# A change to a kernel

A Trainium2 kernel in raw Bass. Each change is traced through the code before it is run; then its result is given, and at the end why.

## The inputs

From the reference program:

~~~python
D_MODEL = 1024
BATCH = 1
SEQ = 128
DEPTH = 2
DEC_BATCH = 1
DEC_SEQ = 256
PAST_LEN = 128
GRID_W = 64
A_WIDTH = D_MODEL // 4
B_WIDTH = D_MODEL // 4
C_WIDTH = D_MODEL // 2
MIX_WIDTH = A_WIDTH + B_WIDTH + C_WIDTH
N_HEADS_ATTN = 8
HEAD_DIM = C_WIDTH // N_HEADS_ATTN
POOL_WINDOWS = (2, 4, 8, 16)
N_POOL_GROUPS = 4
POOL_GROUP_C = B_WIDTH // N_POOL_GROUPS
NA_ROWS_MAX = 8
NA_COLS = 16
NA_QB = NA_COLS
NA_KB = 2 * NA_COLS
PEER_HEADS = 8
PEER_KEYS = 128
PEER_EXPERTS = PEER_KEYS * PEER_KEYS
PEER_TOPK = 16
PEER_QDIM = 256
PEER_HALF = PEER_QDIM // 2
PEER_CHUNK = 128
IN_COLS = 3 * A_WIDTH + B_WIDTH + 3 * C_WIDTH
IN_SPLITS = [A_WIDTH, 2 * A_WIDTH, 3 * A_WIDTH, 3 * A_WIDTH + B_WIDTH,
             3 * A_WIDTH + B_WIDTH + C_WIDTH, 3 * A_WIDTH + B_WIDTH + 2 * C_WIDTH]
N_MOD = 6
EPS = 1e-6
NEG_INF = -1e30
kernel_name = 'hybrid_conv_pool_natten_peer_diffusion_step'
_drawn_inputs = setup_inputs
def setup_inputs(seed: int = 0) -> dict:
    key = jax.random.key(seed)
    ks = jax.random.split(key, 21)
    nrm = jax.random.normal
    f32 = jnp.float32
    D = D_MODEL
    return {
        'x_prompt': nrm(ks[0], (BATCH, SEQ, D), f32),
        'x_sample': nrm(ks[1], (DEC_BATCH, DEC_SEQ, D), f32),
        'c': nrm(ks[2], (DEC_BATCH, D), f32),
        'cache_k': nrm(ks[3], (DEC_BATCH, DEPTH, N_HEADS_ATTN, PAST_LEN, HEAD_DIM), f32),
        'cache_v': nrm(ks[4], (DEC_BATCH, DEPTH, N_HEADS_ATTN, PAST_LEN, HEAD_DIM), f32),
        'c_ctx': nrm(ks[5], (D,), f32),
        'norm1_g': 1.0 + 0.1 * nrm(ks[6], (DEPTH, D), f32),
        'norm2_g': 1.0 + 0.1 * nrm(ks[7], (DEPTH, D), f32),
        'w_ada': nrm(ks[8], (DEPTH, D, N_MOD * D), f32) * (0.5 * D ** -0.5),
        'b_ada': 0.02 * nrm(ks[9], (DEPTH, N_MOD * D), f32),
        'w_in': nrm(ks[10], (DEPTH, D, IN_COLS), f32) * D ** -0.5,
        'conv_w': nrm(ks[11], (DEPTH, 3, A_WIDTH), f32) * 3 ** -0.5,
        'pool_w': nrm(ks[12], (DEPTH, N_POOL_GROUPS, POOL_GROUP_C, POOL_GROUP_C), f32) * POOL_GROUP_C ** -0.5,
        'pool_scale': 1.0 + 0.1 * nrm(ks[13], (DEPTH, B_WIDTH), f32),
        'rpb': 0.1 * nrm(ks[14], (DEPTH, N_HEADS_ATTN, 2 * NA_ROWS_MAX - 1, 2 * NA_COLS - 1), f32),
        'w_out': nrm(ks[15], (DEPTH, MIX_WIDTH, D), f32) * MIX_WIDTH ** -0.5,
        'peer_wq': nrm(ks[16], (DEPTH, D, PEER_HEADS * PEER_QDIM), f32) * D ** -0.5,
        'peer_subkeys': nrm(ks[17], (DEPTH, PEER_HEADS, 2, PEER_KEYS, PEER_HALF), f32) * PEER_HALF ** -0.5,
        'peer_u': nrm(ks[18], (DEPTH, PEER_EXPERTS, D), f32) * D ** -0.5,
        'peer_v': nrm(ks[19], (DEPTH, PEER_EXPERTS, D), f32) * 0.5,
        'final_g': 1.0 + 0.1 * nrm(ks[20], (D,), f32),
    }
def setup_inputs(seed=0):
    import zlib
    import numpy as np
    out = dict(_drawn_inputs(seed))
    spreads = {}
    factors = {'rpb': 7.575}
    for name, (base, spread) in spreads.items():
        noise = np.random.default_rng([zlib.crc32(name.encode()), seed]).standard_normal(out[name].shape)
        drawn = base * np.exp(spread * noise) if base else spread * noise
        out[name] = __import__('jax').numpy.asarray(drawn.astype(out[name].dtype))
    for name, factor in factors.items():
        out[name] = (out[name] * factor).astype(out[name].dtype)
    return out
~~~

## The kernel

This version passes the check below. Parts that the changes do not touch are left out, as marked.

~~~python
from contextlib import ExitStack
import numpy as np
import concourse.bass as bass
from concourse import mybir
F32 = mybir.dt.float32
F32R = mybir.dt.float32r
U32 = mybir.dt.uint32
BF16 = mybir.dt.bfloat16
ALU = mybir.AluOpType
ACT = mybir.ActivationFunctionType
AX = mybir.AxisListType
P = 128
# ... lines 13 to 17 left out
TB = T // P
# ... lines 19 to 34 left out
PH, TOPK, NK = 8, 16, 128
HP = 2 * PH
# ... lines 37 to 39 left out
NEG = -3.0e38
ROW_ADA, ROW_G1, ROW_G2, ROW_PS, ROW_CONV, ROW_FG, NROWS = 0, 48, 56, 64, 66, 72, 80
SH1, SC1, GT1, SH2, SC2, GT2 = (KC * i for i in range(6))
C_ID, C_ONE, C_IOTA, C_TOK, C_RCNT = 0, 128, 256, 384, 392
NCONST = C_RCNT + 2 * T
N_ADA1, N_ADA2, N_IN, N_OUT, N_WQ = 8, 16, 10, 4, 8
N_MOD = 24
MOD_UNIT = 32
W_IN0 = (N_ADA1, 0)
W_ADA2 = (W_IN0[0] + N_IN, None)
W_OUT0 = (W_ADA2[0] + N_ADA2, N_IN)
W_WQ0 = tuple(n + N_OUT for n in W_OUT0)
W_SK0 = tuple(n + N_WQ for n in W_WQ0)
W_PER = tuple(n + 2 for n in W_SK0)
WR = 4
AR = 4
U_PER = NB // 2
V_PER = 2 * NG
SP_OUT0, SP_WQ0 = 2 * N_IN, 2 * (N_IN + N_OUT)
N_SPLIT = SP_WQ0 + 2 * N_WQ
assert all(n % WR == 0 for n in W_PER) and U_PER % WR == 0 and V_PER % WR == 0
FILLS = (W_PER[0] + U_PER + V_PER) // WR
ADA_TURN = 18
OUT_AHEAD = 21
# ... lines 64 to 71 stand in the diff
LATE_OUT = {0: (), 1: (0,), 2: (1,), 3: (2,), 4: (3, 4)}
# ... lines 73 to 78 stand in the diff
    def __init__(self, nc, ctx, name, per, credit=0):
        self.sem = ctx.enter_context(nc.semaphore(name))
        self.per, self.credit = per, credit
    def at(self, l, k):
        return l * self.per + (self.credit + k)
class Chain:
    def __init__(self, eng, sig, base, per):
        self.eng, self.sem, self.base, self.per, self.n = eng, sig.sem, base, per, 0
    def then(self, ins, passed=None):
        self.n += 1
        ins.then_inc(self.sem, 1)
        self.eng.wait_ge(self.sem, self.base + self.n)
        if passed is not None:
            self.eng.sem_inc(passed.sem, 1)
    def close(self):
        assert self.n == self.per, (self.n, self.per)
def build(nc, x_t, c_t, c_rows, vecs_t, w_ada, w_mod, w_in, w_out, w_q, subkeys_t, u_t, v_t, bias_t, pool_t, ck_t, cv_t, consts,
          y_n, k_t, v_n):
    ctx = ExitStack()
    place = [BASE]
    def at(name, shape, dtype=F32, offset=None):
        size = (2 if dtype == BF16 else 4) * int(np.prod(shape[1:]))
        if offset is None:
            offset = place[0]
            place[0] += -(-size // 32) * 32
        assert offset + size <= nc.sbuf_usable_end, (name, offset + size)
        return nc.alloc_sbuf_tensor_at(name, list(shape), dtype, offset=offset)
# ... lines 106 to 115 left out
    mods = (mods_0, at("mods_next", [P, 6 * KC, 2], offset=silu_at))
    gs = (gs_0, at("gs_next", [P, 2, KC, 2], offset=silu_at + 6 * KC * 2 * 4))
# ... lines 118 to 123 left out
    best = at("best", [P, PH, TOPK])
    best_iu = at("best_iu", [P, PH, TOPK], U32)
    part = at("part", [P, 2, PH, TOPK])
    split_end = place[0]
    gate_hi = at("gate_hi", [P, P], F32R, offset=split_end - 4 * (2 * PH * TOPK + 2 * PH * TOPK))
    gate_lo = at("gate_lo", [P, P], offset=split_end - 4 * (PH * TOPK + 2 * PH * TOPK))
# ... lines 130 to 155 left out
    vT = at("vT", [P, 4, T], offset=pr_at)
# ... lines 157 to 163 left out
    hidden_end = place[0]
    s_sb = at("s_sb", [P, HP, NK])
    s_all = at("s_all", [P, TB - 1, HP, NK])
    picked = at("picked", [P, 3, PH * TOPK])
    gsum = at("gsum", [P, 2, PH])
    one_a = at("one_a", [P, 4, P])
    one_b = at("one_b", [P, 4, P])
    top_s = at("top_s", [P, HP, TOPK])
    place[0] -= 4 * HP * TOPK
    two_b = [at("two_b", [P, 4, 2, P], F32R)]
    two_a = [at("two_a", [P, 4, P], F32R)]
    g_all = at("g_all", [P, NK, P])
    pq = at("pq", [P, HP, T], offset=place[0] - 4 * NK * P)
    h_at = BASE + 4 * C_RCNT + 4 * KC * T
    left = at("left", [P, HP, NK], offset=h_at)
    two_b.append(at("two_b_next", [P, 4, 2, P], F32R, offset=h_at))
    two_a.append(at("two_a_next", [P, 4, P], F32R, offset=h_at + 4 * 8 * P))
    pickT = at("pickT", [P, 3, P], offset=h_at + 4 * HP * NK)
    top_i = at("top_i", [P, HP, TOPK], offset=h_at + 4 * HP * NK + 12 * P)
    top_iu = at("top_iu", [P, HP, TOPK], U32, offset=h_at + 4 * HP * NK + 12 * P + 4 * HP * TOPK)
    place[0] = hidden_end
    v_hi = at("v_hi", [P, 4, 512], F32R)
    v_lo = at("v_lo", [P, 4, 512], F32R)
    w_hi = at("w_hi", [P, 2 * G, T], F32R)
    w_lo = at("w_lo", [P, 2 * G, T], F32R)
    w32 = at("w32", [P, 2, T])
    gate2 = at("gate2", [P, 2, G, T])
    act2 = at("act2", [P, 2, G, T], offset=h_at)
    acc = at("acc", [P, TB, D])
    c_b = at("c_b", [P, 2, D])
    mod_w = at("mod_w", [P, 2, 2, D])
    mod_p = at("mod_p", [P, D])
# ... lines 196 to 201 stand in the diff
    gate_dram = nc.dram_tensor("gate_scratch", (NK, P, T), F32).ap()
    row_dram = nc.dram_tensor("row_scratch", (1, 2 * D), F32).ap()
    act_dram = nc.dram_tensor("act_scratch", (NB, P, T), F32).ap()
    gate_cells = gate_dram.rearrange("a b (t o) -> (a b t) o", o=1)
    ident = cst[:, C_ID:C_ID + P]
    ones = cst[:, C_ONE:C_ONE + P]
    iota = cst[:, C_IOTA:C_IOTA + P]
    token = cst[:, C_TOK:C_TOK + 1]
    def S(name, per, credit=0):
        return Signal(nc, ctx, name, per, credit)
    const_ld = S("const_ld", 0)
    x_ld = S("x_ld", 0)
    c_ld = S("c_ld", 0)
    vec_ld = S("vec_ld", 0)
    silu_rdy = S("silu_rdy", 0)
    zero_rdy = S("zero_rdy", 0)
    w_ld = [S(f"w_ld{i}", 16 * FILLS) for i in range(WR)]
    mix_ld = S("mix_ld", 16)
    w_used = S("w_used", W_PER[0])
    sq_rdy = S("sq_rdy", 2 * KC)
    sum_mm = S("sum_mm", 2)
    var_rdy = S("var_rdy", 2)
    std_rdy = S("std_rdy", 2)
# ... lines 225 to 266 left out
    pq_mm = S("pq_mm", HP)
    pq_mul = S("pq_mul", HP, credit=4)
    pq_evac = S("pq_evac", HP, credit=2)
    sc_mm = S("sc_mm", 4 * TB)
    sc_evac = S("sc_evac", 4 * TB)
    route_ch = S("route_ch", ROUTE_STEPS * TB)
    gexp_in = S("gexp_in", TB)
    gexp_rdy = S("gexp_rdy", TB)
    pk_rdy = S("pk_rdy", GT)
    pk_mm = S("pk_mm", GT)
    pk_evac = S("pk_evac", GT)
    NQ = GT * GATE_STEPS
    one_rdy = S("one_rdy", NQ)
    gq_mm = S("gq_mm", NQ, credit=1)
    gq_evac = S("gq_evac", NQ, credit=1)
    ghi_rdy = S("ghi_rdy", GT)
    glw_rdy = S("glw_rdy", GT)
    hot_rdy = S("hot_rdy", NQ)
    two_rdy = S("two_rdy", NQ)
    tq_mm = S("tq_mm", NQ, credit=2)
    half_rdy = S("half_rdy", NQ)
    tq_evac = S("tq_evac", NQ, credit=2)
    g_st = [S(f"g_st{i}", 16 * GT, credit=16) for i in range(PIECES)]
    nought_rdy = S("nought_rdy", 0)
# ... lines 291 to 296 stand in the diff
    h_mm = S("h_mm", NB, credit=2)
    gelu_rdy = S("gelu_rdy", NB, credit=2)
    act_st = [S(f"act_st{i}", 16 * (NB // AR), credit=16) for i in range(AR)]
    ga_ld = [S(f"ga_ld{i}", 32 * (NG // 2)) for i in range(2)]
    w32_rdy = S("w32_rdy", NB)
    whi_rdy = S("whi_rdy", NB)
    wlo_rdy = S("wlo_rdy", NB)
    NV = 2 * NB
    vhi_rdy = S("vhi_rdy", NV)
    vlo_rdy = S("vlo_rdy", NV, credit=4 * G)
    v_mm = S("v_mm", NV, credit=4)
    ac_evac = S("ac_evac", 2)
    ah_evac = S("ah_evac", 1)
    xa_mm = S("xa_mm", KC)
    xa_evac = S("xa_evac", KC, credit=KC)
    y_st = S("y_st", 0)
    gt_st = S("gt_st", 0)
    fin_ld = S("fin_ld", 0)
    xt_mm = S("xt_mm", 0)
    xt_evac = S("xt_evac", 0)
    og_rdy = S("og_rdy", 0)
    xo2_rdy = S("xo2_rdy", 0)
    oq_rdy = S("oq_rdy", 0)
    ov_rdy = S("ov_rdy", 0)
# ... lines 321 to 333 left out
    pool_passed = S("pool_passed", 0)
# ... lines 335 to 382 left out
    def _(sp):
        for sig in g_st:
            sp.sem_inc(sig.sem, sig.credit)
        for sig in act_st:
            sp.sem_inc(sig.sem, sig.credit)
# ... lines 388 to 391 left out
        for l in range(DEPTH):
# ... lines 393 to 409 left out
            def store_gates(tb, piece):
                keys = slice(piece * (NK // PIECES), (piece + 1) * (NK // PIECES))
                sp.dma_start(gate_dram[keys, :, bass.ds(tb * P, P)].rearrange("a b t -> b a t"), g_all[:, keys]) \
                  .then_inc(g_st[piece].sem, 16)
# ... lines 414 to 418 left out
                for b in range(2):
                    p = 2 * ((s + 1) % 2) + b
                    sp.dma_start(act_dram[i * (2 * WR) + (2 * (s - WR - 1) + b)], act_h[:, p]) \
                      .then_inc(act_st[p].sem, 16)
            def more_u(i, gates_of=None, pieces=(), acts=True):
                for s in range(WR):
                    sp.wait_ge(ulo_rdy.sem, ulo_rdy.at(l, 0) + (i * (2 * WR) + 2 * (s + 1 - WR)))
                    load_u(i * WR + s, s)
                    if acts or s:
                        store_acts(i, s)
                    if s < len(pieces):
                        sp.wait_ge(ulo_rdy.sem, ulo_rdy.at(l, 0) + (i * (2 * WR) + 2 * (s + 1 - WR) + 1))
                        store_gates(gates_of, pieces[s])
            more_u(1, acts=False)
            more_u(2)
            def gates_made(tb):
                sp.wait_ge(gq_evac.sem, gq_evac.at(l, (tb - SCATTERED + 1) * GATE_STEPS))
                sp.sem_inc(sp_passed.sem, 1)
                sp.wait_ge(tq_evac.sem, tq_evac.at(l, (tb - SCATTERED + 1) * GATE_STEPS))
                sp.sem_inc(sp_passed.sem, 1)
            for turn in range(3, NB // 8):
                tb = max((b for b in range(SCATTERED, TB) if GATES_END[b] < turn), default=None)
                pieces = GATE_PIECES.get(turn - GATES_END[tb] - 1, ()) if tb is not None else ()
# ... lines 442 to 449 stand in the diff
                    sp.dma_start(dst[:, buf], src[bass.ds(g * G, G)].rearrange("b e t -> e b t")) \
                      .then_inc(ga_ld[buf].sem, 16)
            def load_v(g, half, slot):
                sp.dma_start(wring[:, slot].rearrange("p k n -> p (k n)"), v_t[l, g, half]).then_inc(w_ld[slot].sem, 16)
            for n in range(WR + 1):
                if n < WR:
                    sp.wait_ge(ulo_rdy.sem, ulo_rdy.at(l, NB + 2 * (n + 1 - WR)))
# ... lines 457 to 462 stand in the diff
                        sp.sem_inc(sp_passed.sem, 1)
                    for sig in act_st:
                        sp.wait_ge(sig.sem, sig.at(l, 16 * (4 * G // AR)))
                        sp.sem_inc(sp_passed.sem, 1)
                    sp.wait_ge(sc_st.sem, sc_st.at(l, 16 * PH * TOPK))
                    sp.sem_inc(sp_passed.sem, 1)
                    load_ga(0, 0)
                    sp.wait_ge(g_st[2].sem, g_st[2].at(l, 16 * GT))
                    sp.sem_inc(sp_passed.sem, 1)
                    load_ga(1, 1)
            def group_loads(g, n, ga=True):
                if ga:
                    sp.wait_ge(w32_rdy.sem, l * NB + (g - 1) * G)
                    load_ga(g, n)
                for half in range(2):
                    slot = 2 * n + half
                    sp.wait_ge(vlo_rdy.sem, l * NV + (g * (2 * G) + (G * (half - 3) + vlo_rdy.credit)))
# ... lines 480 to 485 stand in the diff
            for sig in act_st:
                sp.wait_ge(sig.sem, sig.at(l, 16 * (NB // AR)))
                sp.sem_inc(sp_passed.sem, 1)
            with sp.Fori(2, NG // 2) as i:
                for n in range(2):
                    group_loads(i * 2 + n, n)
        for tb in range(TB):
            for half, done, src in ((0, ya_rdy, x_n), (1, yv_rdy, acc)):
                sp.wait_ge(done.sem, tb + 1)
                sp.dma_start(y_n[tb, :, half * 512:(half + 1) * 512], src[:, tb, half * 512:(half + 1) * 512]).then_inc(y_st.sem, 16)
        sp.wait_ge(y_st.sem, 16 * 2 * TB)
    @block.gpsimd
    def _(pool):
        nc.gpsimd.memset(silu_c[:], 0.0).then_inc(zero_rdy.sem, 1)
        def next_modulation():
            for sig in g_st:
                pool.wait_ge(sig.sem, sig.at(0, 16 * GT))
            for sig in act_st:
                pool.wait_ge(sig.sem, sig.at(0, 16 * (2 * G // AR)))
            pool.dma_start(c_b[:].rearrange("p v k -> p (v k)"), c_rows[:, 0:2 * D].to_broadcast([P, 2 * D])) \
                .then_inc(cb_ld.sem, 16)
            def load_mod(n):
                pool.dma_start(mod_w[:, n % 2].rearrange("p r k -> p (r k)"), w_mod[n]).then_inc(mod_ld[n % 2].sem, 16)
# ... lines 509 to 515 left out
            ch.then(nc.gpsimd.tensor_tensor(mods[1][:], mods[1][:],
                                            vec_all[:, 1, 0:6 * KC].unsqueeze(2).to_broadcast([P, 6 * KC, 2]), ALU.add))
            for which, (scale, gain) in enumerate(((SC1, ROW_G1), (SC2, ROW_G2))):
                last = nc.gpsimd.tensor_scalar(gs[1][:, which], mods[1][:, scale:scale + KC], 1.0, None, ALU.add)
            ch.then(last)
            for which, (scale, gain) in enumerate(((SC1, ROW_G1), (SC2, ROW_G2))):
                last = nc.gpsimd.tensor_tensor(gs[1][:, which], gs[1][:, which],
                                               vec_all[:, 1, gain:gain + KC].unsqueeze(2).to_broadcast([P, KC, 2]),
                                               ALU.mult)
            ch.then(last)
            ch.close()
            pool.sem_inc(next_mods_rdy.sem, 1)
        for l in range(DEPTH):
            pool.wait_ge(xa_evac.sem, xa_evac.at(l, 0))
            pool.sem_inc(pool_passed.sem, 1)
            nc.gpsimd.memset(pool_in[:], 0.0).then_inc(pad_rdy.sem, 1)
            nc.gpsimd.memset(norm_t[:, 2, T:TS], 1.0).then_inc(pad_rdy.sem, 1)
            if l == 0:
                pool.wait_ge(w_used.sem, w_used.at(0, N_ADA1))
                pool.sem_inc(pool_passed.sem, 1)
            pool.dma_start(rcnt[:].rearrange("p b t -> p (b t)"), consts[:, C_RCNT:]).then_inc(mix_ld.sem, 16)
            pool.dma_start(pool_blk[:], pool_t[l]).then_inc(poolw_ld.sem, 16)
            pool.dma_start(bias[:].rearrange("p a h k -> p (a h k)"), bias_t[l]).then_inc(bias_ld.sem, 16)
            pool.dma_start(cKT[:].rearrange("p k m -> p (k m)"), ck_t[l]).then_inc(cache_ld.sem, 16)
            pool.dma_start(cV[:], cv_t[l]).then_inc(cache_ld.sem, 16)
            pool.wait_ge(pj_evac.sem, pj_evac.at(l, 16))
            pool.wait_ge(vt_evac.sem, vt_evac.at(l, 4))
            pool.sem_inc(pool_passed.sem, 1)
            pool.dma_start(v_n[l], vN[:, 0]).then_inc(kv_st.sem, 16)
            pool.dma_start(k_t[l], kT[:, :, 0:TCTX]).then_inc(kv_st.sem, 16)
            pool.wait_ge(kv_st.sem, kv_st.at(l, 32))
            pool.sem_inc(pool_passed.sem, 1)
            if l == 0:
                pool.wait_ge(w_used.sem, w_used.at(0, W_ADA2[0] + N_ADA2))
                nc.gpsimd.memset(nought[:], 0.0).then_inc(nought_rdy.sem, 1)
                pool.wait_ge(nought_rdy.sem, 1)
            for piece in range(PIECES):
                keys = slice(piece * (NK // PIECES), (piece + 1) * (NK // PIECES))
                pool.dma_start(gate_dram[keys, :, 0:P].rearrange("a b t -> b a t"),
                               nought[:].unsqueeze(1).to_broadcast([P, NK // PIECES, P])).then_inc(nought_st.sem, 16)
            pool.wait_ge(nought_st.sem, nought_st.at(l, 16 * PIECES))
            pool.sem_inc(pool_passed.sem, 1)
            pool.wait_ge(sc_rdy.sem, sc_rdy.at(l, 1))
            pool.sem_inc(pool_passed.sem, 1)
            for n in range(PH):
# ... lines 561 to 567 stand in the diff
                next_modulation()
            if l + 1 == DEPTH:
                for v in range(2):
                    pool.dma_start(row_dram[:, v * D:(v + 1) * D].rearrange("a (k p) -> p (a k)", p=P), mods[l][:, GT2:GT2 + KC, v], allow_slow_non_contiguous=True) \
                        .then_inc(gt_st.sem, 16)
                pool.wait_ge(gt_st.sem, 32)
                for sig in g_st:
                    pool.wait_ge(sig.sem, sig.at(l, 16 * GT))
                pool.dma_start(gate_rows[:].rearrange("p v k -> p (v k)"), row_dram.to_broadcast([P, 2 * D])).then_inc(fin_ld.sem, 16)
                pool.dma_start(g_row[:], c_rows[:, 2 * D:3 * D].to_broadcast([P, D])).then_inc(fin_ld.sem, 16)
    @block.tensor
    def _(pe):
        for sig in (gq_mm, tq_mm, h_mm, v_mm):
            pe.sem_inc(sig.sem, sig.credit)
        def sums(N, blocks):
            for k in blocks:
                pe.wait_ge(sq_rdy.sem, N * KC + (k + 1))
                last = nc.tensor.matmul(ps[:, 5, 0:T], ones, h[:, k], start=(k == 0), stop=(k == KC - 1))
                if k == KC - 1:
                    last.then_inc(sum_mm.sem, 1)
        def added_turned(l, k):
            pe.wait_ge(ac_evac.sem, ac_evac.at(l, 1 if k < KC // 2 else 2))
            if k >= KC // 2:
                pe.wait_ge(ah_evac.sem, ah_evac.at(l, 1))
            pe.wait_ge(xa_evac.sem, xa_evac.at(l, k - 1))
            for tb in range(TB):
# ... lines 594 to 602 left out
        for l in range(DEPTH):
# ... lines 604 to 632 left out
            def columns_split(M):
                pe.wait_ge(cl_rdy.sem, cl_rdy.at(l, M + 1))
                if M % 2:
                    pe.sem_inc(w_used.sem, 1)
# ... lines 637 to 749 left out
            def route_scores(tb):
                for n in range(4):
# ... lines 752 to 761 left out
                    if tb == TB - 1 and n % 2:
                        pe.wait_ge(sc_mm.sem, sc_mm.at(l, 4 * tb + n + 1))
                        pe.sem_inc(w_used.sem, 1)
            for tb in range(TB):
                route_scores(tb)
            def hidden_step(jb, s):
                J = l * NB + (jb * 8 + s)
                pe.wait_ge(ulo_rdy.sem, J + 1)
                pe.wait_ge(gelu_rdy.sem, J + 1)
                for k in range(KC):
                    for n, (u, hx) in enumerate(((u_hi, h_lo), (u_hi, h_hi), (u_lo, h_hi))):
                        last = nc.tensor.matmul(ps[:, 6 + s % 2, 0:T], u[:, s % 2, k], hx[:, k, 0:T],
                                                start=(k == 0 and n == 0), stop=(k == KC - 1 and n == 2))
                last.then_inc(h_mm.sem, 1)
            pe.wait_ge(sl_rdy.sem, sl_rdy.at(l, 8))
            pe.sem_inc(pe_passed.sem, 1)
            for tb in range(TB):
                for s in range(LEAD_STEPS[tb] + TOPK_STEPS):
                    hidden_step(TB_AT[tb], s)
# ... lines 781 to 784 left out
                for k in range(3):
                    last = nc.tensor.transpose(ps[:, 2, k * P:(k + 1) * P], picked[:, k], ident)
# ... lines 787 to 804 left out
            def unit_step(i, n, last_units):
# ... lines 806 to 820 left out
                if last_units and l + 1 < DEPTH:
                    for k in {13: (0, 1), 14: (2,)}.get(n, ()):
# ... lines 823 to 828 left out
            pe.sem_inc(pe_passed.sem, 1)
            output_units(pe, unit_step)
    @block.scalar
    def _(act):
        for sig in (pj_evac, vt_evac, exp_rdy, t_evac, o_evac, pq_evac, gq_evac, gelu_rdy):
            act.sem_inc(sig.sem, sig.credit)
        def output_square(half, tb):
            act.wait_ge(xo2_rdy.sem, TB * half + tb + 1)
            nc.scalar.activation(gate2[:, half].rearrange("p g t -> p (g t)")[:, tb * 512:(tb + 1) * 512], acc[:, tb, half * 512:(half + 1) * 512],
                                 ACT.Square, accum_out=fin[:, half, tb:tb + 1]).then_inc(oq_rdy.sem, 1)
# ... lines 839 to 880 left out
        for l in range(DEPTH):
# ... lines 882 to 915 left out
            for m in range(2 * N_IN):
# ... lines 917 to 921 left out
                for i in LATE_OUT.get(m, (m,)):
# ... lines 923 to 927 left out
            for n in range(NU + 2):
# ... lines 929 to 935 left out
                if n < NU:
                    keys = P if unit(n)[1] == 0 else KEYS
                    act.wait_ge(nmax_rdy.sem, nmax_rdy.at(l, n + 1))
                    nc.scalar.activation(pr[:, n % 3, 0:keys], ps[:, s_bank(n), 0:keys], ACT.Exp,
                                         bias=stat[:, n % 3, 1:2], accum_out=stat[:, n % 3, 2:3]) \
# ... lines 941 to 979 left out
            for m in range(HP):
# ... lines 981 to 986 left out
                for i in LATE_OUT.get(m, (m,)):
# ... lines 988 to 990 left out
            def hidden_step(jb, s, split=True, gelu=True):
                J = l * NB + (jb * 8 + s)
                if gelu:
                    p = (s - 1) % AR
                    act.wait_ge(h_mm.sem, J + h_mm.credit)
                    act.wait_ge(act_st[p].sem, act_st[p].at(l, 0) + (jb * (8 // AR) + (s - 1) // AR) * 16)
                    nc.scalar.activation(act_h[:, p], ps[:, 6 + p % 2, 0:T], ACT.Gelu_apprx_tanh) \
                        .then_inc(gelu_rdy.sem, 1)
                if split:
                    slot, b = ((s + 1) // 2) % WR, (s + 1) % 2
                    if b == 0:
                        act.wait_ge(w_ld[slot].sem, (jb + (l * FILLS + W_PER[l] // WR + (s + 1) // 8 + 1)) * 16)
                    act.wait_ge(h_mm.sem, J + h_mm.credit)
                    nc.scalar.copy(u_hi[:, b].rearrange("p k e -> p (k e)"),
                                   wring[:, slot].rearrange("p k n -> p (k n)")[:, b * D:(b + 1) * D]) \
                        .then_inc(uhi_rdy.sem, 1)
# ... lines 1007 to 1017 left out
            for tb in range(TB):
                for s in range(LEAD_STEPS[tb] + TOPK_STEPS):
                    hidden_step(TB_AT[tb], s, gelu=s > 0 or 0 < tb <= SCATTERED)
                    if s == LEAD_STEPS[tb] + EXP_STEP:
                        act.wait_ge(gexp_in.sem, l * TB + tb + 1)
                        nc.scalar.activation(picked[:, 2], picked[:, 2], ACT.Exp).then_inc(gexp_rdy.sem, 1)
# ... lines 1024 to 1029 left out
                for sig in g_st:
                    act.wait_ge(sig.sem, sig.at(l, 0) + (tb - SCATTERED) * 16)
                    act.sem_inc(act_passed.sem, 1)
# ... lines 1033 to 1065 left out
            act.wait_ge(sc_st.sem, sc_st.at(l, 16 * PH * TOPK))
            act.sem_inc(act_passed.sem, 1)
# ... lines 1068 to 1123 left out
    def _(dve):
        for sig in (tq_evac, xo_evac, vlo_rdy, xa_evac, pj_mul, pq_mul):
            dve.sem_inc(sig.sem, sig.credit)
        V = nc.vector
        def inverse_root(N, between=None):
# ... lines 1129 to 1131 left out
            V.tensor_scalar(var, ps[:, 5, 0:T], 1.0 / D, EPS, ALU.mult, ALU.add).then_inc(var_rdy.sem, 1)
# ... lines 1133 to 1136 left out
            ch.then(V.tensor_tensor(t, r, r, ALU.mult))
            ch.then(V.tensor_tensor(t, t, var, ALU.mult))
            ch.then(V.tensor_scalar(t, t, -0.5, 1.5, ALU.mult, ALU.add))
            ch.then(V.tensor_tensor(r, r, t, ALU.mult))
            ch.close()
        def query_factor(l):
            dve.wait_ge(pad_rdy.sem, pad_rdy.at(l, 2))
            V.tensor_scalar(norm_t[:, 3, 0:TS], norm_t[:, 2, 0:TS], SCALE, None, ALU.mult).then_inc(qf_rdy.sem, 1)
        def normalised(l, pair):
            k = 2 * pair
            V.tensor_tensor(h[:, k:k + 2], x[:, k:k + 2], norm_t[:, 2, 0:T].unsqueeze(1).to_broadcast([P, 2, T]), ALU.mult) \
                .then_inc(xn_rdy.sem, 1)
        def gains(l, pair):
            k = 2 * pair + 1
            dve.wait_ge(xn_rdy.sem, xn_rdy.at(l, pair + 1))
            for v in range(2):
                last = V.tensor_scalar(h[:, k, seg_cols(v)], h[:, k, seg_cols(v)], gs[l][:, 1, k, v:v + 1],
                                       mods[l][:, SH2 + k, v:v + 1], ALU.mult, ALU.add)
# ... lines 1155 to 1160 left out
        def scaled_low(l, which, hi, lo, k):
            dve.wait_ge(gh_rdy.sem, gh_rdy.at(l, which * (KC + 1) + k + 2))
            for v in range(2):
                last = V.scalar_tensor_tensor(lo[:, k, seg_cols(v)], x[:, k, seg_cols(v)], gs[l][:, which, k, v:v + 1],
                                              hi[:, k, seg_cols(v)].bitcast(F32), ALU.mult, ALU.subtract)
# ... lines 1166 to 1170 left out
        def add_gated(l, gate_row, bank, k, evac):
            for v in range(2):
                last = V.scalar_tensor_tensor(x[:, k, seg_cols(v)], ps[:, bank, seg_cols(v)],
                                              mods[l][:, gate_row + k, v:v + 1], x[:, k, seg_cols(v)],
                                              ALU.mult, ALU.add)
# ... lines 1176 to 1182 left out
        def gated(half, tb):
            cols = slice(half * 512, (half + 1) * 512)
            V.tensor_tensor(acc[:, tb, cols], ps[:, 3 * half + tb], gate_rows[:, min(tb, 1), cols], ALU.mult).then_inc(og_rdy.sem, 1)
        def residual(half, tb):
            cols = slice(half * 512, (half + 1) * 512)
            dve.wait_ge(og_rdy.sem, TB * half + tb + 1)
            V.tensor_tensor(acc[:, tb, cols], acc[:, tb, cols], x_n[:, tb, cols], ALU.add).then_inc(xo2_rdy.sem, 1)
        def inverse_root_rows():
# ... lines 1191 to 1193 left out
            ch.then(V.tensor_tensor(var, fin[:, 0], fin[:, 1], ALU.add))
            V.tensor_scalar(var, var, 1.0 / D, EPS, ALU.mult, ALU.add).then_inc(ov_rdy.sem, 1)
            dve.wait_ge(os_rdy.sem, 1)
            ch.then(V.reciprocal(r, std))
            ch.then(V.tensor_tensor(t, r, r, ALU.mult))
            ch.then(V.tensor_tensor(t, t, var, ALU.mult))
            ch.then(V.tensor_scalar(t, t, -0.5, 1.5, ALU.mult, ALU.add))
            ch.close()
            V.tensor_tensor(r, r, t, ALU.mult).then_inc(or_rdy.sem, 1)
            dve.wait_ge(or_rdy.sem, 1)
        dve.wait_ge(const_ld.sem, 16)
        for l in range(DEPTH):
            def modulation(which, banks, scale, gain):
                dve.wait_ge(ada_tr.sem, ada_tr.at(l, which + 1))
                ch = Chain(dve, mods_ch, mods_ch.at(l, which), 1)
                for i, bank in enumerate(banks):
                    rows = slice(16 * (which + i), 16 * (which + i + 1))
                    last = V.tensor_tensor(mods[0][:, rows], ps[:, bank].rearrange("p (j v) -> p j v", v=32)[:, :, 0:2],
                                           vec_all[:, 0, rows].unsqueeze(2).to_broadcast([P, 16, 2]), ALU.add)
                ch.then(last)
                ch.close()
                V.scalar_tensor_tensor(gs[0][:, which], mods[0][:, scale:scale + KC], 1.0,
                                       vec_all[:, 0, gain:gain + KC].unsqueeze(2).to_broadcast([P, KC, 2]),
                                       ALU.add, ALU.mult).then_inc(mods_rdy.sem, 1)
# ... lines 1218 to 1222 left out
            def projected(m):
# ... lines 1224 to 1231 left out
                V.tensor_tensor(col_t[:, m % 2, 0:TS], ps[:, pj_bank(m), 0:TS], norm_t[:, 3 if 8 <= m < 12 else 2, 0:TS], ALU.mult) \
# ... lines 1233 to 1245 left out
            else:
# ... lines 1247 to 1254 left out
                V.tensor_tensor(col_t[:, 0, 0:TS], ps[:, pj_bank(0), 0:TS], norm_t[:, 2, 0:TS], ALU.mult) \
# ... lines 1256 to 1260 left out
            ch.then(V.tensor_tensor(conv_u[:], branch[:, 4:6], branch[:, 0:2], ALU.mult))
# ... lines 1262 to 1264 left out
            for b in range(2):
                last = V.tensor_scalar(y[:, b], conv_u[:, b], tap(1, b), None, ALU.mult)
            ch.then(last)
            projected(9)
            for w, to, of in ((0, 1, 0), (2, 0, 1)):
                for b in range(2):
                    for lo, hi in SEGS:
                        n = hi - lo - 1
                        out = y[:, b, lo + to:lo + to + n]
                        last = V.scalar_tensor_tensor(out, conv_u[:, b, lo + of:lo + of + n], tap(w, b), out,
                                                      ALU.mult, ALU.add)
# ... lines 1276 to 1278 left out
            V.tensor_tensor(y[:, 0:2], y[:, 0:2], branch[:, 2:4], ALU.mult)
            dve.wait_ge(pj_evac.sem, pj_evac.at(l, 8))
            ch = Chain(dve, pool_ch, pool_ch.at(l, 0), 6)
            ch.then(V.tensor_tensor(pool_s[:, :, 1:PW], pool_in[:, :, 0:PW - 1], pool_in[:, :, 1:PW], ALU.add))
            projected(12)
            ch.then(V.tensor_tensor(pool_r[:, :, 2:PW - 1], pool_s[:, :, 1:PW - 2], pool_s[:, :, 3:PW], ALU.add))
            projected(13)
            ch.then(V.tensor_tensor(pool_s[:, 1, 4:PW - 3], pool_r[:, 1, 2:PW - 5], pool_r[:, 1, 6:PW - 1], ALU.add))
            ch.then(V.tensor_tensor(pool_r[64:P, 1, 8:PW - 7], pool_s[64:P, 1, 4:PW - 11], pool_s[64:P, 1, 12:PW - 3],
                                    ALU.add))
# ... lines 1289 to 1291 left out
            for v, (lo, hi) in enumerate(SEGS):
                cols = slice(SEG_AT[v], SEG_AT[v] + hi - lo)
                last = V.tensor_tensor(pool_d[:, :, lo:hi], pool_s[:, :, cols], rcnt[:, :, lo:hi], ALU.mult)
# ... lines 1295 to 1304 left out
            for b, bank in enumerate((4, 5)):
                last = V.tensor_scalar(y[:, 2 + b], ps[:, bank, 0:T], vec_all[:, l, ROW_PS + b:ROW_PS + b + 1], None,
                                       ALU.mult)
            last.then_inc(branch_rdy.sem, 1)
            ch = Chain(dve, att_ch, att_ch.at(l, 0), 2 * NU)
            for n in range(NU + 1):
                if n < NU:
# ... lines 1312 to 1315 left out
                    V.tensor_scalar(stat[:, n % 3, 1:2], stat[:, n % 3, 0:1], -1.0, None, ALU.mult) \
# ... lines 1317 to 1327 left out
                if n >= 1:
# ... lines 1329 to 1332 left out
                    V.tensor_scalar(pr[:, m % 3, 0:keys], pr[:, m % 3, 0:keys], stat[:, m % 3, 3:4], None,
                                    ALU.mult).then_inc(pr_rdy.sem, 1)
# ... lines 1335 to 1344 left out
                scaled_low(l, 1, g2_hi, g2_lo, k)
            def queried(m):
                dve.wait_ge(pq_mm.sem, pq_mm.at(l, m + 1))
                dve.wait_ge(pq_evac.sem, pq_evac.at(l, m - 1))
                V.tensor_tensor(col_t[:, m % 2, 0:TS], ps[:, pq_bank(m), 0:TS], norm_t[:, 2, 0:TS], ALU.mult) \
                    .then_inc(pq_mul.sem, 1)
            inverse_root(2 * l + 1, between=lambda: columns_low(l, SP_WQ0 + 2))
            columns_low(l, SP_WQ0 + 3)
            queried(0)
            for m in range(1, HP):
                if 1 < m < HP - 2:
                    columns_low(l, SP_WQ0 + 2 + m)
                queried(m)
                if m in NORM_AT:
                    pair = NORM_AT.index(m)
                    normalised(l, pair)
                    gains(l, pair)
                if m - 1 in NORM_AT:
                    low(1, h, NORM_AT.index(m - 1))
            def hidden_step(jb, s):
                J = l * NB + (jb * 8 + s)
                slot, b = ((s + 1) // 2) % WR, (s + 1) % 2
                dve.wait_ge(uhi_rdy.sem, J + 2)
                V.tensor_tensor(u_lo[:, b].rearrange("p k e -> p (k e)"),
# ... lines 1369 to 1380 stand in the diff
                    V.max(top_s[:, n, 0:8], scored[:, n])
                hidden_step(at_, 0)
                for n in range(HP // 2, HP):
                    last = V.max(top_s[:, n, 0:8], scored[:, n])
                ch.then(last)
                hidden_step(at_, 1)
                for n in range(HP // 2):
                    V.match_replace(left[:, n], top_s[:, n, 0:8], scored[:, n], NEG)
                hidden_step(at_, 2)
                for n in range(HP // 2, HP):
                    last = V.match_replace(left[:, n], top_s[:, n, 0:8], scored[:, n], NEG)
                ch.then(last)
                hidden_step(at_, 3)
                for n in range(HP // 2):
                    V.max_index(top_iu[:, n, 0:8], top_s[:, n, 0:8], scored[:, n])
                hidden_step(at_, 4)
                for n in range(HP // 2, HP):
                    V.max_index(top_iu[:, n, 0:8], top_s[:, n, 0:8], scored[:, n])
                hidden_step(at_, 5)
                for n in range(HP // 2):
                    V.max(top_s[:, n, 8:16], left[:, n])
                hidden_step(at_, 6)
                for n in range(HP // 2, HP):
                    last = V.max(top_s[:, n, 8:16], left[:, n])
# ... lines 1405 to 1414 left out
                cand = scored.rearrange("p (h q) (a b) -> p h (q a) b", q=2, b=TOPK)
                ch.then(V.tensor_tensor(cand, tops[:, :, 0].unsqueeze(3).to_broadcast([P, PH, TOPK, TOPK]),
                                        tops[:, :, 1].unsqueeze(2).to_broadcast([P, PH, TOPK, TOPK]), ALU.add))
# ... lines 1418 to 1421 left out
                for n in range(PH):
# ... lines 1423 to 1425 left out
                for n in range(PH):
# ... lines 1427 to 1429 left out
                for n in range(PH):
                    V.max_index(best_iu[:, n, 0:8], best[:, n, 0:8], cands[:, n])
                hidden_step(at_, 13)
                for n in range(PH):
                    last = V.max(best[:, n, 8:16], lefts[:, n])
                ch.then(last)
                gates = picked[:, 2].rearrange("p (h k) -> p h k", k=TOPK)
                V.tensor_tensor(gates, best[:], best[:, :, 0:1].to_broadcast([P, PH, TOPK]), ALU.subtract) \
                    .then_inc(gexp_in.sem, 1)
                hidden_step(at_, 14)
                for n in range(PH):
# ... lines 1441 to 1445 left out
                ch.then(V.tensor_scalar(part_u[:, 1], best_iu[:], TOPK - 1, None, ALU.bitwise_and))
                ch.then(V.tensor_copy(part[:], part_u))
                left4 = left[:].rearrange("p (h q) (a b) -> p h (q a) b", q=2, b=TOPK)
                keys_i = top_i[:].rearrange("p (h q) k -> p h q k", q=2)
                picks = (cand, left4)
                def same_place(q):
                    return V.tensor_tensor(picks[q].rearrange("p h a b -> p (h a) b"),
                                           part[:, q].rearrange("p h k -> p (h k)").unsqueeze(2)
                                           .to_broadcast([P, PH * TOPK, TOPK]),
                                           iota[:, 0:TOPK].unsqueeze(1).to_broadcast([P, PH * TOPK, TOPK]),
                                           ALU.is_equal)
                def key_there(q):
                    return V.tensor_tensor(picks[q], picks[q],
                                           keys_i[:, :, q].unsqueeze(2).to_broadcast([P, PH, TOPK, TOPK]), ALU.mult)
                ch.then(same_place(0))
                hidden_step(at_, 16)
                ch.then(same_place(1))
                hidden_step(at_, 17)
                key_there(0)
                hidden_step(at_, 18)
                ch.then(key_there(1))
                hidden_step(at_, 19)
                dve.wait_ge(gexp_rdy.sem, B + 1)
                ch.then(V.reduce_sum(gsum[:, 0], gates, AX.X))
                ch.then(V.reciprocal(gsum[:, 1], gsum[:, 0]))
                ch.close()
                V.tensor_tensor(gates, gates, gsum[:, 1].unsqueeze(2).to_broadcast([P, PH, TOPK]), ALU.mult)
                if tb < SCATTERED:
                    sc = Chain(dve, sc_ch, sc_ch.at(l, 0), 4)
                    sc.then(V.reduce_sum(picked[:, 0], picks[0].rearrange("p h a b -> p (h a) b"), AX.X))
                    hidden_step(at_, 20)
                    sc.then(V.reduce_sum(picked[:, 1], picks[1].rearrange("p h a b -> p (h a) b"), AX.X))
                    hidden_step(at_, 21)
                    sc.then(V.scalar_tensor_tensor(picked[:, 0], picked[:, 0], float(NK), picked[:, 1], ALU.mult, ALU.add))
# ... lines 1480 to 1487 stand in the diff
                hidden_step(at_, 20)
                V.reduce_sum(picked[:, 1], picks[1].rearrange("p h a b -> p (h a) b"), AX.X) \
                    .then_inc(pk_rdy.sem, 1)
                hidden_step(at_, 21)
                hidden_step(at_, 22)
                hidden_step(at_, 23)
                B = l * GT + tb - SCATTERED
                dve.wait_ge(pk_evac.sem, B + 1)
                dve.sem_inc(dve_passed.sem, 1)
                dve.wait_ge(ghi_rdy.sem, B + 1)
                V.tensor_tensor(gate_lo[:], pickT[:, 2], gate_hi[:].bitcast(F32), ALU.subtract).then_inc(glw_rdy.sem, 1)
                def one_hots(Q, g):
                    tokens = slice(8 * g + 4, 8 * g + 8)
                    dve.wait_ge(tq_mm.sem, Q + 1)
                    V.tensor_tensor(two_a[g % 2][:], iota.unsqueeze(1).to_broadcast([P, 4, P]),
                                    pickT[:, 1, tokens].unsqueeze(2).to_broadcast([P, 4, P]), ALU.is_equal)
                    V.tensor_tensor(two_b[g % 2][:, :, 1], iota.unsqueeze(1).to_broadcast([P, 4, P]),
                                    pickT[:, 0, tokens].unsqueeze(2).to_broadcast([P, 4, P]), ALU.is_equal)
                    for k in range(2, 4):
                        t = 8 * g + 4 + k
                        last = V.tensor_scalar(two_b[g % 2][:, k, 0], iota, pickT[:, 0, t:t + 1],
                                               gate_hi[:, t:t + 1].bitcast(F32), ALU.is_equal, ALU.mult)
                    last.then_inc(hot_rdy.sem, 1)
                def halves_added(Q, g):
                    to = g_all[:, :, 8 * g + 4:8 * g + 8]
                    dve.wait_ge(half_rdy.sem, Q + 1)
                    V.tensor_tensor(to, two_halves(g)[:, 1], to, ALU.add).then_inc(tq_evac.sem, 1)
                one_hots(B * GATE_STEPS, 0)
                for g in range(GATE_STEPS):
                    Q = B * GATE_STEPS + g
                    dve.wait_ge(gq_mm.sem, Q + 1)
                    V.tensor_tensor(one_a[:], iota.unsqueeze(1).to_broadcast([P, 4, P]),
                                    pickT[:, 1, 8 * g:8 * g + 4].unsqueeze(2).to_broadcast([P, 4, P]), ALU.is_equal)
                    for k in range(4):
                        t = 8 * g + k
                        last = V.tensor_scalar(one_b[:, k], iota, pickT[:, 0, t:t + 1],
                                               pickT[:, 2, t:t + 1], ALU.is_equal, ALU.mult)
# ... lines 1525 to 1540 left out
            def w_mult(B, buf, b, p):
                V.tensor_tensor(w32[:, p], act2[:, buf, b], gate2[:, buf, b], ALU.mult).then_inc(w32_rdy.sem, 1)
# ... lines 1543 to 1559 left out
            dve.sem_inc(dve_passed.sem, 1)
# ... lines 1561 to 1565 left out
            def unit_step(i, n, last_units):
# ... lines 1567 to 1578 left out
                if l == 0:
                    m, even = divmod(i * (4 * G) + n - MOD_UNIT - 1, 2)
                    if not even and 0 <= m < 4 * N_MOD:
# ... lines 1582 to 1584 left out
                        V.tensor_tensor_reduce(mod_p[:], mod_w[:, m // 4 % 2, m // 2 % 2], c_b[:, m % 2], 1.0, 0.0,
                                               ALU.mult, ALU.add, mods[1][:, m // 2, m % 2:m % 2 + 1]) \
# ... lines 1587 to 1604 left out
                if last_units and l + 1 == DEPTH:
# ... lines 1606 to 1614 left out
                    if n == 14:
                        dve.wait_ge(xo2_rdy.sem, TB)
                        for tb in range(TB):
                            V.tensor_tensor(x_n[:, tb, 0:512], acc[:, tb, 0:512], g_row[:, 0:512], ALU.mult) \
                                .then_inc(yf_rdy.sem, 1)
            output_units(dve, unit_step, looped=l > 0)
            if l + 1 == DEPTH:
# ... lines 1622 to 1630 left out
                for tb in range(TB):
                    V.scalar_tensor_tensor(acc[:, tb, 512:1024], acc[:, tb, 512:1024], fin[:, 4, tb:tb + 1], g_row[:, 512:1024],
                                           ALU.mult, ALU.mult).then_inc(yv_rdy.sem, 1)
# ... lines 1634 to 1703 left out
~~~

## The check

Each version is built for the chip and then run in the instruction-level simulator with its race detector on. The run must end, and the outputs must be finite and agree with the reference within bounds. A version can fail by a data race, a semaphore race, a deadlock, NaN or inf, wrong values, a read of memory that it has not written, or a refusal by the build. The simulator fills memory that was never written with NaN and refuses most reads of bytes that still belong to an earlier tile.

## Change 1, to the kernel above

~~~diff
--- before.py
+++ after.py
@@ -64,8 +64,8 @@
 TOPK_STEPS, GATE_STEPS = 24, 16
 SCATTERED = 1
 GT = TB - SCATTERED
-LEAD_STEPS = (0, 0, 0)
-TB_AT = (0, 3, 8)
+LEAD_STEPS = (0, 16, 0)
+TB_AT = (0, 3, 10)
 GATES_AT = tuple(TB_AT[tb] + (LEAD_STEPS[tb] + TOPK_STEPS) // 8 for tb in range(TB))
 GATES_END = tuple(at + GATE_STEPS // 8 for at in GATES_AT)
 EXP_STEP = 16
@@ -73,6 +73,7 @@
 NORM_AT = (6, 8, 10, 12)
 PIECES = 8
 GATE_PIECES = {0: (0, 1, 2), 1: (3, 4, 5), 2: (6, 7)}
+TAIL_PIECES = {2: (3,), 3: (4,)}
 ROUTE_STEPS = 16
 BASE = 16512
 class Signal:
@@ -196,6 +197,9 @@
     gate_rows, g_row = c_b, mod_p
     scat_i = at("scat_i", [P, PH * TOPK], U32, offset=hidden_end)
     scat_g = at("scat_g", [P, PH * TOPK], offset=hidden_end + 4 * PH * TOPK)
+    scat_e = at("scat_e", [P, PH * TOPK], offset=hidden_end + 8 * PH * TOPK)
+    scat_p = at("scat_p", [P, PH * TOPK], offset=hidden_end + 12 * PH * TOPK)
+    scat_t = at("scat_t", [P, 8, PH * TOPK], offset=hidden_end + 16 * PH * TOPK)
     nought = at("nought", [P, P], offset=silu_at + 4 * 8 * KC * 2)
     x_n = mod_w[:].rearrange("p a r k -> p (a r) k")[:, 0:TB]
     ps = ctx.enter_context(nc.psum_tensor([P, 8, 512], F32))
@@ -291,6 +295,7 @@
     nought_st = S("nought_st", 16 * PIECES)
     sc_ch = S("sc_ch", 4)
     sc_rdy = S("sc_rdy", 1)
+    sp_rdy = S("sp_rdy", LEAD_STEPS[1])
     sc_st = S("sc_st", 16 * PH * TOPK)
     uhi_rdy = S("uhi_rdy", NB)
     ulo_rdy = S("ulo_rdy", NB)
@@ -442,8 +447,9 @@
                 if pieces and pieces[0] == 0:
                     gates_made(tb)
                 more_u(turn, tb, pieces)
+            gates_made(TB - 1)
             store_acts(NB // (2 * WR), 0)
-            for piece in (6, 7):
+            for piece in range(3):
                 store_gates(TB - 1, piece)
             def load_ga(g, buf):
                 for dst, src in ((gate2, gate_dram), (act2, act_dram)):
@@ -457,6 +463,8 @@
                     load_v(n // 2, n % 2, n)
                 if n:
                     store_acts(NB // (2 * WR), n)
+                for piece in TAIL_PIECES.get(n, ()):
+                    store_gates(TB - 1, piece)
                 if n == 1:
                     for sig in g_st[:2]:
                         sp.wait_ge(sig.sem, sig.at(l, 16 * GT))
@@ -480,6 +488,8 @@
                     load_v(g, half, slot)
             for n in range(2):
                 group_loads(2 + n, n)
+                for piece in ((5,), (6, 7))[n]:
+                    store_gates(TB - 1, piece)
             for sig in g_st[3:]:
                 sp.wait_ge(sig.sem, sig.at(l, 16 * GT))
                 sp.sem_inc(sp_passed.sem, 1)
@@ -561,7 +571,7 @@
                 for k in range(TOPK):
                     j = n * TOPK + k
                     pool.indirect_dma_start(gate_cells, bass.IndirectOffsetOnAxis(ap=scat_i[:, j:j + 1], axis=0),
-                                            scat_g[:, j:j + 1], None, compute_op=ALU.add).then_inc(sc_st.sem, 16)
+                                            scat_g[:, j:j + 1], None, compute_op=ALU.bypass).then_inc(sc_st.sem, 16)
                 pool.wait_ge(sc_st.sem, sc_st.at(l, 16 * TOPK * (n + 1)))
                 pool.sem_inc(pool_passed.sem, 1)
             if l == 0:
@@ -1369,12 +1379,21 @@
                                 wring[:, slot].rearrange("p k n -> p (k n)")[:, b * D:(b + 1) * D],
                                 u_hi[:, b].rearrange("p k e -> p (k e)").bitcast(F32), ALU.subtract) \
                     .then_inc(ulo_rdy.sem, 1)
+            def lead_step(s):
+                dve.wait_ge(sp_rdy.sem, sp_rdy.at(l, s + 1))
+                for j in range(8 * s, 8 * s + 8):
+                    last = V.scalar_tensor_tensor(scat_t[:, j % 8], scat_e[:], scat_e[:, j:j + 1], scat_p[:], ALU.is_equal, ALU.mult,
+                                                  accum_out=scat_g[:, j:j + 1])
+                last.then_inc(sc_rdy.sem if s == LEAD_STEPS[1] - 1 else sp_rdy.sem, 1)
             hidden_step(0, -1)
             for tb in range(TB):
                 B = l * TB + tb
                 ch = Chain(dve, route_ch, B * ROUTE_STEPS, ROUTE_STEPS)
                 at_ = TB_AT[tb] + LEAD_STEPS[tb] // 8
                 scored = s_sb[:] if tb == 0 else s_all[:, tb - 1]
+                for s in range(LEAD_STEPS[tb]):
+                    lead_step(s)
+                    hidden_step(TB_AT[tb], s)
                 dve.wait_ge(sc_evac.sem, sc_evac.at(l, 4 * (tb + 1)))
                 dve.sem_inc(dve_passed.sem, 1)
                 for n in range(HP // 2):
@@ -1480,8 +1499,9 @@
                     hidden_step(at_, 22)
                     sc.then(V.tensor_scalar(picked[:, 1], picked[:, 0], float(T), token, ALU.mult, ALU.add))
                     sc.close()
-                    V.tensor_copy(scat_g[:], picked[:, 2])
-                    V.tensor_copy(scat_i[:], picked[:, 1]).then_inc(sc_rdy.sem, 1)
+                    V.tensor_copy(scat_e[:], picked[:, 0])
+                    V.tensor_copy(scat_p[:], picked[:, 2])
+                    V.tensor_copy(scat_i[:], picked[:, 1]).then_inc(sp_rdy.sem, 1)
                     hidden_step(at_, 23)
                     continue
                 V.reduce_sum(picked[:, 0], picks[0].rearrange("p h a b -> p (h a) b"), AX.X)
~~~

### Trace

1. The hunks, in order.
- Constants: `LEAD_STEPS` becomes (0, 16, 0) and `TB_AT` becomes (0, 3, 10). `GATES_AT` and `GATES_END` follow.
- `TAIL_PIECES`: pieces 3 and 4 go into the `n` loop.
- New SBUF names `scat_e`, `scat_p` and `scat_t` at `hidden_end` + 1024, 1536 and 2048.
- New semaphore `sp_rdy`, 16 per layer.
- SP: `gates_made(TB - 1)` after the turn loop, then pieces 0 to 2 in place of 6 and 7.
- SP: pieces 3 and 4 at n = 2 and 3.
- SP: pieces 5, 6 and 7 after `group_loads(2 + n, n)`.
- Pool: the scatter changes from `ALU.add` to `ALU.bypass`.
- DVE: `lead_step`, with 16 lead steps for tb = 1. It touches `sp_rdy`, `sc_rdy`, `scat_t`, `scat_g`.
- DVE: copies into `scat_e`, `scat_p` and `scat_i`; the last increments `sp_rdy`.

2. Schedule numbers. `gate_dram` is (NK, P, T) and `act_dram` is (NB, P, T), both indexed by group in `load_ga`, which gives NB = 128 and 16 turns. TB = 3. Before: `GATES_AT` = (3, 6, 11), `GATES_END` = (5, 8, 13). After: `GATES_AT` = (3, 8, 13), `GATES_END` = (5, 10, 15). Block 0 covers turns 0 to 2 (`continue` skips its gates). Block 1 has its lead in turns 3 and 4, top-k in 5 to 7 and gates in 8 and 9. Block 2 has top-k in 10 to 12 and gates in 13 and 14. One turn remains, 15. Earlier, block 1 ended at 8 with no lead, and turns 13 to 15 remained. The filler loops on PE, ACT and DVE are left out. The printed PE and ACT loops already use `LEAD_STEPS[tb] + TOPK_STEPS`. On DVE, `at_` = 3 + 2 = 5 follows lead steps 0 to 15, so J stays contiguous on all three engines.

3. SP turn loop. Turn 11: tb = 1, key 0, pieces (0, 1, 2), `gates_made(1)`. Turn 12: (3, 4, 5). Turn 13: (6, 7). Turns 14 and 15: keys 3 and 4, nothing. Block 2 needs 15 < turn, never met, so all eight pieces come later: 0 to 2, 3, 4, 5, 6, 7. Each `g_st` still gets GT = 2 stores per layer.

4. Deadlock from `g_all`? ACT writes block 2's gates only after `g_st` reaches `sig.at(l, 0) + 16`, so after pieces 6 and 7 of block 1, issued in turn 13 at s = 0 and 1. Piece 7 waits `ulo_rdy` ≥ 104 + 2(2 − 4) + 1 = 101. DVE's `hidden_step(jb, s)` splits block 8·jb + s + 1, so turn 12 ends with the count at 105, and the loads these steps need are from turn 13's first slots or earlier. The later waits of turn 13 (up to 102) are met before turn 13 as well. The cycle does not close. `gates_made(2)` needs all loads of turn 15, issued before it, and activation stores. ACT's gelu in turn 14, s = 7, waits on the store of block 114. `store_acts(15, s)` covers 120 + 2(s − 5) + b, so 110 to 117, issued inside the loop. Every dependency of the gates lies ahead of the wait.

5. Late pieces against `load_ga`. Each piece holds 16 keys. Groups 0 and 1 wait on `g_st[:2]` and `g_st[2]`; those pieces are issued before n = 1. `group_loads(2)` and `(3)` run before the `g_st[3:]` wait, with G left out. For G = 4 they read keys 8 to 15; for G = 8, up to key 31. Either is inside pieces 0 and 1.

6. Does `g_all` survive until piece 7? `g_all` starts at `hidden_end` + 8192 + 16384 + 1536 + 64 + 2048 + 2048 + 4096 + 2048 = +36416. The value-phase buffers from `hidden_end`, with G = 4 and T = 384: `v_hi` and `v_lo` 16384, `w_hi` and `w_lo` 24576, ending at +40960. So `w_lo`, `w32`, `gate2`, `acc` overlap `g_all`. A key is 512 bytes per partition and a piece is 8192. Piece 0 spans +36416 to +44608, piece 1 to +52800, piece 2 to +60992, piece 3 to +69184. `w32` spans +40960 to +44032. `gate2` buffer 0 spans +44032 to +50176 (pieces 0, 1) and buffer 1 to +56320 (pieces 1, 2). This matches the passing waits exactly: `g_st[:2]` before `load_ga(0, 0)`, `g_st[2]` before `load_ga(1, 1)`, which confirms G = 4. `acc` spans +56320 to +68608, inside pieces 2 and 3. `c_b` follows to +76800, and its writer waits on all `g_st`.

7. Is `acc` written before piece 3 is read? The `acc` writers in the printed lines are `gated` and the end-of-layer evacuation (`ac_evac`, 2 per layer), after all value matmuls. Those depend on groups 4 onward, loaded after SP's `g_st[3:]` wait. `mod_p` and `mod_w` writes follow `next_modulation`'s waits. The first `w32` and `w_lo` writes follow `ga_ld`, hence `g_st[:2]`; lines for `w_lo` are left out. Pieces 5 to 7 wait behind `w32_rdy` and `vlo_rdy`, which need only groups 0 to 2. The l = 0 DVE `mod` work starts at unit 33, two loop trips in, after those increments.

8. Scatter buffers alias `s_sb`: `scat_t` ends at 2048 + 4096 = 6144 < 8192. `s_sb` is `picks[0]` for block 0, last read by the first chained `reduce_sum`. The copies come after `sc.close()`. `scat_e` reads `picked[:, 0]`, written two chain steps earlier. Block 1 uses `s_all`, and `v_hi` reuse lies behind `sc_st` on ACT.

9. `sp_rdy` counts. The `scat_i` copy gives 1. Lead step s waits for s + 1 and increments, for s = 0 to 14, reaching 16 = `per`. Step 15 waits for 16 and increments `sc_rdy`. The wait for 1 orders the reads of `scat_e` and `scat_p`, through the last of three in-order DVE copies. Each `scat_t[:, j % 8]` rewrite follows the prior step's increment, and the eight ops within a step write different slices. The increment sits on an op with an accumulator output; the Trainium skill (VectorE: DVE Perf Modes) describes such an op as two instructions, and where the builder places the increment is not in the printed lines.

10. `picked[:, 2]`: ACT's Exp for block 1 follows `gexp_in`, after the copy on DVE. ACT's step moves to 16 + 16.

11. Values. Per token, `scat_g[j]` = Σ (e == e_j)·p, the total over duplicates of expert e_j. Indices below 16384 are exact in fp32. All duplicates write the same total onto zeroed cells. Within one DMA the token offset makes indices unique, as the Trainium skill (DMA: Bandwidth & Descriptors) requires. Across heads, the `sc_st` wait per n orders duplicate writes; within a head the 16 experts differ. This assumes `accum_out` starts each sum afresh with add.

12. Operands. All are fp32 SBUF at partition 0, with one pointer scalar. `sc_rdy` comes two turns later; only SP's and ACT's end-of-phase `sc_st` waits depend on it.

13. Weighing. No certain fault was found. The riskiest new access is the late read of `g_all` pieces 3 to 7 beneath `acc`, `c_b`, `mod_w` and `mod_p`, closed by the `g_st[3:]` wait and Pool's waits on all `g_st`. The residual risks are a flagged race among the 16 bypass scatters or on `scat_g`. The version is expected to pass.

Verdict before the run: it passes the check (chance of passing: 66 in 100).

### Result

The version passed the check. It also gave the right result on a Trainium2 chip.

## Why change 1 passed

A near version failed with a data race:

~~~text
RaceCondition: Single-core race (core 0)
WRITE(scat_t_130) without proper synchronization with prior op WRITE(scat_t_130) which is DVE instruction #453, but this WRITE is only synchronized with DVE instructions through #451.
[cut]
~~~

From that version to this one:

~~~diff
--- before.py
+++ after.py
@@ -200,5 +200,5 @@
     scat_e = at("scat_e", [P, PH * TOPK], offset=hidden_end + 8 * PH * TOPK)
     scat_p = at("scat_p", [P, PH * TOPK], offset=hidden_end + 12 * PH * TOPK)
-    scat_t = at("scat_t", [P, PH * TOPK], offset=hidden_end + 16 * PH * TOPK)
+    scat_t = at("scat_t", [P, 8, PH * TOPK], offset=hidden_end + 16 * PH * TOPK)
     nought = at("nought", [P, P], offset=silu_at + 4 * 8 * KC * 2)
     x_n = mod_w[:].rearrange("p a r k -> p (a r) k")[:, 0:TB]
@@ -296,5 +296,5 @@
     sc_ch = S("sc_ch", 4)
     sc_rdy = S("sc_rdy", 1)
-    sp_rdy = S("sp_rdy", 1)
+    sp_rdy = S("sp_rdy", LEAD_STEPS[1])
     sc_st = S("sc_st", 16 * PH * TOPK)
     uhi_rdy = S("uhi_rdy", NB)
@@ -573,6 +573,6 @@
                     pool.indirect_dma_start(gate_cells, bass.IndirectOffsetOnAxis(ap=scat_i[:, j:j + 1], axis=0),
                                             scat_g[:, j:j + 1], None, compute_op=ALU.bypass).then_inc(sc_st.sem, 16)
-            pool.wait_ge(sc_st.sem, sc_st.at(l, 16 * PH * TOPK))
-            pool.sem_inc(pool_passed.sem, 1)
+                pool.wait_ge(sc_st.sem, sc_st.at(l, 16 * TOPK * (n + 1)))
+                pool.sem_inc(pool_passed.sem, 1)
             if l == 0:
                 next_modulation()
@@ -1381,11 +1381,9 @@
                     .then_inc(ulo_rdy.sem, 1)
             def lead_step(s):
-                if s == 0:
-                    dve.wait_ge(sp_rdy.sem, sp_rdy.at(l, 1))
+                dve.wait_ge(sp_rdy.sem, sp_rdy.at(l, s + 1))
                 for j in range(8 * s, 8 * s + 8):
-                    last = V.scalar_tensor_tensor(scat_t[:], scat_e[:], scat_e[:, j:j + 1], scat_p[:], ALU.is_equal, ALU.mult,
+                    last = V.scalar_tensor_tensor(scat_t[:, j % 8], scat_e[:], scat_e[:, j:j + 1], scat_p[:], ALU.is_equal, ALU.mult,
                                                   accum_out=scat_g[:, j:j + 1])
-                if s == LEAD_STEPS[1] - 1:
-                    last.then_inc(sc_rdy.sem, 1)
+                last.then_inc(sc_rdy.sem if s == LEAD_STEPS[1] - 1 else sp_rdy.sem, 1)
             hidden_step(0, -1)
             for tb in range(TB):
~~~

The place most open to failure was `scat_t`, the unread main output of the 128 accumulating ops in `lead_step`.

Two lines protect it. `scat_t[:, j % 8]` gives the eight ops of a step separate slices. `dve.wait_ge(sp_rdy.sem, sp_rdy.at(l, s + 1))` holds each step until the last op of the previous step has incremented. The count is 1 from the `scat_i` copy plus 15 steps, which gives 16, the value of `LEAD_STEPS[1]`.

The near version wrote `scat_t[:]` whole in every op and waited only at `s == 0`. The message shows a DVE write to `scat_t` unordered against DVE instruction #453, synchronized only through #451. Likely #451 is the `scat_i` copy, #453 is j = 0 and the flagged write is j = 1.

The rule comes from the message: the race detector does not take queue order on DVE as ordering two writes to the same bytes. The Trainium skill (VectorE: DVE Perf Modes) measures stale data for a same-engine read after a write and does not cover a write after a write. The near version on a chip: not run.

The late gate stores hold because the printed overwriters of pieces 3 to 7 follow SP's `g_st[3:]` wait or Pool's waits on every `g_st`, in `next_modulation` and before the `gate_rows` and `g_row` loads. For the DVE writers the link runs through left-out lines.

The trace in hindsight. Step 9 decided it: separate slices, with each rewrite behind the prior step's increment. Step 13 ranked `g_all` as riskiest, while the near fault was `scat_t`.

Step 4 is false in "up to 102": at s = 3 the wait is 104, still below 105. It is also false in "needs all loads of turn 15": the steps of turn 14 reach block 120 at most, which lies in that turn's first load. Step 7 is false in "are `gated` and the end-of-layer evacuation": `residual` and the closing `scalar_tensor_tensor` also write `acc`, and the evacuation is not printed. Its "after all value matmuls" is not shown either: DVE already reads the finished first half of `acc` at `n == 14` of the last trip. Step 7 also misses the last layer, where `mod_p` is written as `g_row` behind Pool's own `g_st` waits and `mod_w` as `x_n`. Step 12 is false in "only SP's and ACT's": Pool's `next_modulation` and its last-layer loads also come after `sc_rdy`.

Steps 2, 4, 6 and 7 rested on left-out lines or inferred values (filler loops, G = 4, `w_lo`, the DVE `mod` waits).

The result settles that `accum_out` starts each sum afresh, and that no race is flagged on `scat_g` or among the bypass scatters.

To carry over. When a raw Bass change adds a loop of DVE ops kept only for `accum_out`, check their throwaway main output as well. Each rewrite of the same bytes needs its own slice, a wait that covers the earlier writer (on it or on a later DVE op) or an explicit drain, or the race detector refuses it.
